# A change to a kernel

A Trainium2 kernel in Tile. Each change is traced through the code before it is run; then its result is given, and at the end why.

## The inputs

From the reference program:

~~~python
D_MODEL = 1024
BATCH = 1
SEQ = 256
DEPTH = 2
DEC_BATCH = 8
DEC_SEQ = 4
PAST_LEN = 2048
PAGE_SIZE = 128
HEAD_DIM = 64
A_WIDTH = D_MODEL // 2
N_HEADS = A_WIDTH // HEAD_DIM
DECAY_LORA = max(32, int(round(1.8 * D_MODEL ** 0.5 / 32)) * 32)
AAA_LORA = max(32, int(round(1.8 * D_MODEL ** 0.5 / 32)) * 32)
GATE_LORA = max(32, int(round(0.6 * D_MODEL ** 0.8 / 32)) * 32)
A_PROJ = 3 * A_WIDTH + DECAY_LORA + AAA_LORA + GATE_LORA
A_SPLITS = (A_WIDTH, 2 * A_WIDTH, 3 * A_WIDTH, 3 * A_WIDTH + DECAY_LORA, 3 * A_WIDTH + DECAY_LORA + AAA_LORA)
GN_EPS = 64e-5
POOL_WINDOWS = (2, 4, 8, 16)
N_POOL_GROUPS = len(POOL_WINDOWS)
B_WIDTH = D_MODEL // 2
POOL_GW = B_WIDTH // N_POOL_GROUPS
POOL_HIST = max(POOL_WINDOWS) - 1
P_TOTAL = A_PROJ + B_WIDTH
D_FF = 256 * ((8 * D_MODEL // 3 + 255) // 256)
N_SUB = 3
NORM_EPS = 1e-6
kernel_name = "rwkv7_pool_gated_hybrid_step"
_drawn_inputs = setup_inputs
def setup_inputs(seed: int = 0) -> dict:
    key = jax.random.key(seed)
    ks = iter(jax.random.split(key, 48))
    def nrm(shape, scale):
        return jax.random.normal(next(ks), shape, jnp.float32) * scale
    D = D_MODEL
    return {
        "x_prompt": nrm((BATCH, SEQ, D), 1.0),
        "x_sample": nrm((DEC_BATCH, DEC_SEQ, D), 1.0),
        "state_wkv": nrm((DEPTH, DEC_BATCH, N_HEADS, HEAD_DIM, HEAD_DIM), 0.3),
        "state_shift": nrm((DEPTH, DEC_BATCH, 1, A_PROJ), 1.0),
        "state_pool": nrm((DEPTH, DEC_BATCH, POOL_HIST, B_WIDTH), 1.0),
        "c_prompt": nrm((BATCH, D), 1.0),
        "c_sample": nrm((DEC_BATCH, D), 1.0),
        "norm_g": 1.0 + nrm((DEPTH, N_SUB, D), 0.05),
        "w_mod": nrm((DEPTH, D, 3 * N_SUB * D), 0.5 * D ** -0.5),
        "b_mod": nrm((DEPTH, 3 * N_SUB * D), 0.02),
        "w_ffn_in": nrm((DEPTH, 2, D, 2 * D_FF), D ** -0.5),
        "w_ffn_out": nrm((DEPTH, 2, D_FF, D), D_FF ** -0.5),
        "w_in": nrm((DEPTH, D, P_TOTAL), D ** -0.5),
        "mu_shift": jax.random.uniform(next(ks), (DEPTH, A_PROJ), jnp.float32),
        "w0": -1.0 + nrm((DEPTH, A_WIDTH), 1.0),
        "w2": nrm((DEPTH, DECAY_LORA, A_WIDTH), DECAY_LORA ** -0.5),
        "a0": nrm((DEPTH, A_WIDTH), 0.5),
        "a2": nrm((DEPTH, AAA_LORA, A_WIDTH), AAA_LORA ** -0.5),
        "g2": nrm((DEPTH, GATE_LORA, A_WIDTH), GATE_LORA ** -0.5),
        "k_k": 0.85 + nrm((DEPTH, A_WIDTH), 0.05),
        "k_a": 1.0 + nrm((DEPTH, A_WIDTH), 0.05),
        "r_k": nrm((DEPTH, N_HEADS, HEAD_DIM), 0.1),
        "ln_x_w": 1.0 + nrm((DEPTH, A_WIDTH), 0.05),
        "ln_x_b": nrm((DEPTH, A_WIDTH), 0.02),
        "w_pool": nrm((DEPTH, N_POOL_GROUPS, POOL_GW, POOL_GW), POOL_GW ** -0.5),
        "pool_scale": 1.0 + nrm((DEPTH, B_WIDTH), 0.1),
        "w_br_a": nrm((DEPTH, A_WIDTH, D), A_WIDTH ** -0.5),
        "w_br_b": nrm((DEPTH, B_WIDTH, D), B_WIDTH ** -0.5),
        "w_gate": nrm((DEPTH, D, 2 * D), D ** -0.5),
        "b_gate": nrm((DEPTH, 2 * D), 0.02),
        "w_out": nrm((DEPTH, D, D), D ** -0.5),
        "final_g": 1.0 + nrm((D,), 0.05),
    }
def setup_inputs(seed=0):
    import zlib
    import numpy as np
    out = dict(_drawn_inputs(seed))
    spreads = {}
    factors = {'ln_x_w': 8.0, 'ln_x_b': 21.539, 'b_gate': 8.0, 'pool_scale': 2.992}
    for name, (base, spread) in spreads.items():
        noise = np.random.default_rng([zlib.crc32(name.encode()), seed]).standard_normal(out[name].shape)
        drawn = base * np.exp(spread * noise) if base else spread * noise
        out[name] = __import__('jax').numpy.asarray(drawn.astype(out[name].dtype))
    for name, factor in factors.items():
        out[name] = (out[name] * factor).astype(out[name].dtype)
    return out
~~~

## The kernel

This version passes the check below. Parts that the changes do not touch are left out, as marked.

~~~python
import math
from contextlib import ExitStack
import numpy as np
import concourse.bass as bass
import concourse.tile as tile
from concourse import mybir
F32 = mybir.dt.float32
F32R = mybir.dt.float32r
AF = mybir.ActivationFunctionType
ALU = mybir.AluOpType
AX = mybir.AxisListType
PSUM = bass.MemoryType.PSUM
P = 128
D = 1024
KD = 8
TP = 256
NB = 8
TS = 4
NS = NB * TS
NT = TP + NS
DEPTH = 2
H = 8
HP = 4
CH = 64
NCH = TP // CH
DFF = 2816
KF = DFF // P
A_PROJ = 1824
NPA = 15
HIST = 15
WINDOWS = (2, 4, 8, 16)
PEXT = HIST + TP + NB * (HIST + TS)
SEXT = 1 + TP + NB * (TS + 1)
NC9 = 1 + NB
GN_EPS = 64e-5
NORM_EPS = 1e-6
C_DECAY = math.exp(-0.5)
IN_TILES = (
    [("la", 12)] + [("k", 4 + i) for i in range(4)] + [("r", i) for i in range(4)]
    + [("v", 8 + i) for i in range(4)] + [("gl", 13), ("gl", 14)]
    + [("pool", 15 + i) for i in range(4)]
)
SLOT = 16
STRIP = 8
def ffn_order(l, f):
    o = [("fi", l, f, m, k) for k in range(KD) for m in (0, KF, 1, KF + 1)]
    for j in range(2, KF):
        for m in (j, KF + j):
            o += [("fi", l, f, m, k) for k in range(KD)]
    o += [("fo", l, f, m, k) for m in range(KD) for k in range(KF)]
    return o
def mixer_order(l):
    o = [("in", l, 0, m, k) for k in range(KD) for m in range(4)]
    o += [("in", l, 0, m, k) for m in range(4, len(IN_TILES)) for k in range(KD)]
    for m in range(KD):
        o += [("ga", l, 0, KD + m, k) for k in range(KD)]
        o += [("bb", l, 0, m, k) for k in range(4)]
    o += [("ga", l, 0, m, k) for m in range(KD) for k in range(KD)]
    o += [("ba", l, 0, m, k) for m in range(KD) for k in range(4)]
    for h in range(2):
        o += [("wo", l, 0, m, k) for k in range(KD) for m in range(4 * h, 4 * h + 4)]
    return o
def weight_order():
    o = []
    for l in range(DEPTH):
        o += ffn_order(l, 0) + mixer_order(l) + ffn_order(l, 1)
    return o
PARAMS = [("norm_g", 24), ("b_mod", 72), ("mu", 15), ("w0", 4), ("a0", 4), ("k_k", 4), ("k_a", 4),
# ... lines 69 to 73 left out
NPAR = _o
CONSTS = [("ident", 128), ("bones", 128), ("cm", 128), ("ones", 128), ("hsel", 32), ("hb", 512),
# ... lines 76 to 81 left out
NCST = _o
def make_consts():
    c = np.zeros((P, NCST), np.float32)
    def put(name, a):
        o, w = COFF[name]
        c[: a.shape[0], o:o + w] = a.reshape(a.shape[0], w)
    p = np.arange(P)
    put("ident", np.eye(P, dtype=np.float32))
    same = (p[:, None] // 64 == p[None, :] // 64).astype(np.float32)
    put("bones", same)
    put("cm", np.eye(P, dtype=np.float32) - same / 64.0)
# ... lines 93 to 101 left out
    s, t = p % 64, np.arange(64)
    put("maskp", np.stack([s[:, None] < t, s[:, None] <= t], 1).astype(np.float32))
    s, t = p % 32, np.arange(32)
    blk = s[:, None] // TS == t // TS
    put("masks", np.stack([blk & (s[:, None] < t), blk & (s[:, None] <= t)], 1).astype(np.float32))
    put("bmask", ((p % 32)[:, None] // TS == np.arange(NB)).astype(np.float32))
    put("id32", ((p % 32)[:, None] == np.arange(32)).astype(np.float32))
    put("sel", ((p % 32)[:, None] == np.arange(NC9)).astype(np.float32))
    sc = np.ones(NT, np.float32)
    sc[0:TP:CH] = 0.0
# ... lines 112 to 115 left out
    put("eps", np.full((P, 1), NORM_EPS, np.float32))
    put("gneps", np.full((P, 1), GN_EPS, np.float32))
    return c
class Kernel:
    def __init__(self, ctx, tc, io):
        self.ctx, self.tc, self.nc, self.io = ctx, tc, tc.nc, io
        self.order = weight_order()
        self.wpos = 0
        self.nstrips = len(self.order) // STRIP
        self.raw, self.hl = {}, {}
        self.next_slot, self.next_split = 0, 0
        self.psn = 0
        self.fill = []
    def pool(self, name, bufs=1, **kw):
        return self.ctx.enter_context(self.tc.tile_pool(name=name, bufs=bufs, **kw))
    def load_slot(self):
        s = self.next_slot
        if s * SLOT >= len(self.order):
            return
        t = self.p_raw.tile([P, SLOT * P], F32, tag="raw", name=f"raw{s}")
        self.nc.sync.dma_start(out=t, in_=self.io["wflat"][s])
        self.raw[s] = t
        self.next_slot += 1
    def split_strip(self):
        j = self.next_split
        if j >= self.nstrips:
            return
        s, o = divmod(j * STRIP, SLOT)
        while self.next_slot <= s:
            self.load_slot()
        src = self.raw[s][:, o * P:(o + STRIP) * P]
        wh = self.p_hl.tile([P, STRIP * P], F32R, tag="wh", name=f"wh{j}")
        wl = self.p_hl.tile([P, STRIP * P], F32R, tag="wl", name=f"wl{j}")
        self.nc.scalar.copy(wh, src)
        self.nc.vector.tensor_tensor(out=wl, in0=src, in1=wh.bitcast(F32), op=ALU.subtract)
        self.hl[j] = (wh, wl)
        self.next_split += 1
        if o + STRIP == SLOT:
            del self.raw[s]
            self.load_slot()
    def weight(self, key):
        assert self.order[self.wpos] == key, (self.order[self.wpos], key)
        j, o = divmod(self.wpos, STRIP)
        while self.next_split <= min(j + self.AHEAD, self.nstrips - 1):
            self.split_strip()
        for x in [x for x in self.hl if x < j]:
            del self.hl[x]
        self.wpos += 1
        wh, wl = self.hl[j]
        return wh[:, o * P:(o + 1) * P], wl[:, o * P:(o + 1) * P]
    def mm3(self, ps, key, xh, xl, start, stop):
        wh, wl = self.weight(key)
        mm = self.nc.tensor.matmul
        mm(ps, wh, xh, start=start, stop=False)
        mm(ps, wh, xl, start=False, stop=False)
        mm(ps, wl, xh, start=False, stop=stop)
    def ps_mm(self):
        return self.p_mm.tile([P, 512], F32, tag="mm", name="psmm")
    def ps_wk(self):
        return self.p_wk.tile([P, 512], F32, tag="wk", name="pswk")
    def ps_any(self):
        self.psn += 1
        return self.ps_mm() if self.psn % 2 else self.ps_wk()
    def cst(self, name, rows=P):
        o, w = COFF[name]
        return self.consts[:rows, o:o + w]
    def par(self, l, name, i=None):
        o, w = POFF[name]
        if i is None:
            return self.params[l][:, o:o + w]
        return self.params[l][:, o + i:o + i + 1]
    def run_fill(self, n=1):
        for _ in range(n):
            while self.fill:
                try:
                    next(self.fill[0])
                    break
                except StopIteration:
                    self.fill.pop(0)
            else:
                return
    def drain_fill(self):
        while self.fill:
            self.run_fill()
    def load_mod(self, l, nb):
        t = []
        for h in range(2):
            m = self.p_raw.tile([P, 4, 512], F32, tag="raw", name=f"modw{l}_{nb}_{h}")
            self.nc.sync.dma_start(out=m, in_=self.io["wmod"][l, nb, h])
            t.append(m)
        return t
    def mod_rows(self, l, nb):
        nc = self.nc
        w = self.load_mod(l, nb)
        ps = self.ps_mm()
        for k in range(KD):
            q = k % 4
            nc.tensor.matmul(ps[32 * q:32 * q + 32, :], self.csilu[:, k, :], w[k // 4][:, k % 4, :],
                             start=(k < 4), stop=(k >= 4))
        rows = self.p_rows.tile([P, 512], F32, tag="rows", name="rows")
        nc.vector.tensor_copy(rows, ps)
        return rows
    def mod_cols(self, l, nb, rows):
        nc = self.nc
        ps = self.ps_mm()
        for j in range(4):
            nc.tensor.matmul(ps[:, 9 * j:9 * j + 9], rows[:, 128 * j:128 * j + 128], self.cst("sel"),
                             start=True, stop=True)
        o = POFF["b_mod"][0] + 4 * nb
        nc.vector.tensor_tensor(
            out=self.mod[l][:, 4 * nb:4 * nb + 4, :], in0=ps[:, 0:36].rearrange("p (j c) -> p j c", j=4),
            in1=self.params[l][:, o:o + 4].unsqueeze(2).to_broadcast([P, 4, NC9]), op=ALU.add)
        if nb % 2 == 0:
            return
        slot = nb // 2
        m = self.mod[l][:, 8 * slot:8 * slot + 8, :]
        if slot in (1, 4, 7):
            g = self.par(l, "norm_g")[:, 8 * (slot // 3):8 * (slot // 3) + 8]
            nc.vector.scalar_tensor_tensor(
                out=m, in0=m, scalar=1.0, in1=g.unsqueeze(2).to_broadcast([P, 8, NC9]),
                op0=ALU.add, op1=ALU.mult)
        elif slot in (2, 8):
            nc.vector.tensor_scalar(m, m, 0.5, None, op0=ALU.mult)
    def mod_stream(self, l, blocks):
        prev = None
        for nb in blocks:
            rows = self.mod_rows(l, nb)
            yield
            if prev is not None:
                self.mod_cols(l, *prev)
                yield
            prev = (nb, rows)
        self.mod_cols(l, *prev)
        yield
    def square(self, k):
        nc = self.nc
        x = self.x[:, k, :]
        if k == 0:
            self.ss = self.p_nrm.tile([P, NT], F32, tag="ss", name="ss")
            nc.gpsimd.tensor_tensor(out=self.ss, in0=x, in1=x, op=ALU.mult)
        elif k < KD - 1:
            t = self.p_nrm.tile([P, NT], F32, tag="sq", name="sq")
            nc.gpsimd.tensor_tensor(out=t, in0=x, in1=x, op=ALU.mult)
            nc.gpsimd.tensor_tensor(out=self.ss, in0=self.ss, in1=t, op=ALU.add)
        else:
            self.sq7 = self.p_nrm.tile([P, NT], F32, tag="sq7", name="sq7")
            nc.scalar.activation(out=self.sq7, in_=x, func=AF.Square)
    def rstd(self):
        nc = self.nc
        ps = self.ps_any()
        nc.tensor.matmul(ps[:, :NT], self.cst("ones"), self.ss, start=True, stop=False)
        nc.tensor.matmul(ps[:, :NT], self.cst("ones"), self.sq7, start=False, stop=True)
        r = self.p_nrm.tile([P, NT], F32, tag="rstd", name="rstd")
        nc.scalar.activation(out=r, in_=ps[:, :NT], func=AF.Sqrt, scale=1.0 / D, bias=self.cst("eps"))
        nc.vector.reciprocal(out=r, in_=r)
        return r
    def bc(self, m):
        return m[:, 1:NC9].unsqueeze(2).to_broadcast([P, NB, TS])
    def smp(self, ap):
        return ap.rearrange("p (b t) -> p b t", b=NB)
    def modnorm(self, l, sub):
        nc = self.nc
        r = self.rstd()
        uh = self.p_u.tile([P, KD, NT], F32R, tag="uh", name="uh")
        ul = self.p_u.tile([P, KD, NT], F32R, tag="ul", name="ul")
        for k in range(KD):
            sh = self.mod[l][:, 8 * (3 * sub) + k, :]
            g1 = self.mod[l][:, 8 * (3 * sub + 1) + k, :]
            t = self.p_nrm.tile([P, NT], F32, tag="xn", name="xn", bufs=2)
# ... lines 285 to 293 left out
    def split(self, src, hi, lo):
        self.nc.scalar.copy(hi, src)
        self.nc.vector.tensor_tensor(out=lo, in0=src, in1=hi.bitcast(F32), op=ALU.subtract)
    def residual(self, l, slot, m, ps):
        nc = self.nc
        x = self.x[:, m, :]
        g = self.mod[l][:, 8 * slot + m, :]
        nc.vector.scalar_tensor_tensor(out=x[:, :TP], in0=ps[:, :TP], scalar=g[:, 0:1], in1=x[:, :TP],
                                       op0=ALU.mult, op1=ALU.add)
        t = self.p_nrm.tile([P, NS], F32, tag="rs", name="rs", bufs=2)
        nc.vector.tensor_tensor(out=self.smp(t), in0=self.smp(ps[:, TP:NT]), in1=self.bc(g), op=ALU.mult)
        nc.vector.tensor_tensor(out=x[:, TP:], in0=x[:, TP:], in1=t, op=ALU.add)
        self.square(m)
    def ffn(self, l, f, nfill):
        nc = self.nc
        uh, ul = self.modnorm(l, 0 if f == 0 else 2)
        with self.tc.tile_pool(name=f"ffn{l}{f}", bufs=1) as ph:
            hh = ph.tile([P, KF, NT], F32R, tag="hh", name="hh")
            hl = ph.tile([P, KF, NT], F32R, tag="hlo", name="hl")
            def gated(j, pg, pu):
                s = ph.tile([P, NT], F32, tag="sg", name="sg", bufs=2)
                nc.scalar.activation(out=s, in_=pg[:, :NT], func=AF.Silu)
                h = ph.tile([P, NT], F32, tag="h", name="h", bufs=2)
                nc.vector.tensor_tensor(out=h, in0=s, in1=pu[:, :NT], op=ALU.mult)
                self.split(h, hh[:, j, :], hl[:, j, :])
            first = [self.ps_any() for _ in range(4)]
            for k in range(KD):
                for i, m in enumerate((0, KF, 1, KF + 1)):
                    self.mm3(first[i][:, :NT], ("fi", l, f, m, k), uh[:, k, :], ul[:, k, :], k == 0, k == KD - 1)
            gated(0, first[0], first[1])
# ... lines 324 to 332 left out
            for m in range(KD):
                ps = self.ps_any()
                for k in range(KF):
                    self.mm3(ps[:, :NT], ("fo", l, f, m, k), hh[:, k, :], hl[:, k, :], k == 0, k == KF - 1)
                self.residual(l, 2 if f == 0 else 8, m, ps)
            self.run_fill(nfill)
    def mixer(self, l):
        nc = self.nc
        tc = self.tc
        V, S, G, T = nc.vector, nc.scalar, nc.gpsimd, nc.tensor
        uh, ul = self.modnorm(l, 1)
        es = ExitStack()
        pl = es.enter_context(tc.tile_pool(name=f"mx{l}", bufs=1))
        def f4(name):
            return pl.tile([P, HP, NT], F32, tag=name, name=name)
        AR = pl.tile([P, HP, NCH, 2, CH], F32, tag="AR", name="AR")
        ARs = pl.tile([P, HP, 2, NS], F32, tag="ARs", name="ARs")
        BKs = pl.tile([P, HP, 2, NS], F32, tag="BKs", name="BKs")
        xk, xv, aa, bv, ex = f4("xk"), f4("xv"), f4("aa"), f4("bv"), f4("ex")
        sgl = pl.tile([P, 2, NT], F32, tag="sgl", name="sgl")
        gam = pl.tile([P, HP, NCH + NB], F32, tag="gam", name="gam")
        t2 = pl.tile([P, KD, NT], F32, tag="t2", name="t2")
        gA = pl.tile([P, KD, NT], F32, tag="gA", name="gA")
        shs = pl.tile([P, NPA, NB], F32, tag="shs", name="shs")
        sho = pl.tile([P, NPA, NC9], F32, tag="sho", name="sho")
        mu1 = pl.tile([P, NPA], F32, tag="mu1", name="mu1")
        ka1 = pl.tile([P, HP], F32, tag="ka1", name="ka1")
        nc.scalar.dma_start(out=shs, in_=self.io["shift"][l])
        V.tensor_scalar(mu1, self.par(l, "mu"), -1.0, 1.0, op0=ALU.mult, op1=ALU.add)
        V.tensor_scalar(ka1, self.par(l, "k_a"), -1.0, 1.0, op0=ALU.mult, op1=ALU.add)
        pe_cm = tc.tile_pool(name=f"mxe{l}", bufs=1)
        pe = pe_cm.__enter__()
        def e4(name):
            return pe.tile([P, HP, NT], F32, tag=name, name=name)
        xr, sig, cs, ep, en = e4("xr"), e4("sig"), e4("cs"), e4("ep"), e4("en")
        lora = pe.tile([P, 512], F32, tag="lora", name="lora")
        wpl = pe.tile([P, 4, P], F32, tag="wpl", name="wpl")
        nc.scalar.dma_start(out=lora, in_=self.io["lora"][l])
        nc.scalar.dma_start(out=wpl, in_=self.io["wpool"][l])
        xla = pe.tile([P, NT], F32, tag="xla", name="xla")
        th = pe.tile([64, NT], F32, tag="th", name="th")
        poolo = pe.tile([P, 4, NC9, HIST], F32, tag="poolo", name="poolo")
        def shifted(i, ps, dst):
            ext = pe.tile([P, SEXT], F32, tag="ext", name="ext", bufs=3)
# ... lines 377 to 389 left out
        def pooled(g, ps):
            w = WINDOWS[g]
            px = pe.tile([P, PEXT], F32, tag="px", name="px", bufs=2)
            pxs = px[:, HIST + TP:].rearrange("p (b t) -> p b t", b=NB)
            G.memset(px[:, 0:HIST], 0.0)
            nc.scalar.dma_start(out=poolo[:, g, 1:, :], in_=self.io["poolh"][l][:, g])
            G.tensor_copy(pxs[:, :, 0:HIST], poolo[:, g, 1:, :])
            S.copy(px[:, HIST:HIST + TP], ps[:, :TP])
            S.copy(pxs[:, :, HIST:], self.smp(ps[:, TP:NT]))
            cur, d = px, 1
            while d < w:
                nx = pe.tile([P, PEXT], F32, tag="pw", name="pw", bufs=2)
# ... lines 402 to 404 left out
            dd = pe.tile([P, NT], F32, tag="dd", name="dd", bufs=2)
# ... lines 406 to 416 left out
        def pool_out(g, dd):
            ps = self.ps_mm()
            T.matmul(ps[:, :NT], wpl[:, g, :], dd, start=True, stop=True)
            yb = pe.tile([P, NT], F32, tag="yb", name="yb", bufs=2)
            S.activation(out=yb, in_=ps[:, :NT], func=AF.Copy, scale=self.par(l, "pool_scale", g))
            self.split(yb, ybh[:, g, :], ybl[:, g, :])
        def lora_mm(which):
            for j in range(4):
                ps = self.ps_wk()
                rows = slice(0, 64) if which == "w" else slice(64, 128)
                rhs = th if which == "w" else xla[64:128, :]
                T.matmul(ps[:, :NT], lora[rows, 128 * j:128 * j + 128], rhs, start=True, stop=True)
                dst, b = (sig, "w0") if which == "w" else (aa, "a0")
                S.activation(out=dst[:, j, :], in_=ps[:, :NT], func=AF.Sigmoid, bias=self.par(l, b, j))
        dds = {}
        def project(m, ps):
            name, i = IN_TILES[m]
            if name == "la":
                shifted(i, ps, xla)
                S.activation(out=th, in_=xla[0:64, :], func=AF.Tanh)
            elif name in "krv":
                shifted(i, ps, {"k": xk, "r": xr, "v": xv}[name][:, i % 4, :])
            elif name == "gl":
                shifted(i, ps, sgl[:, i - 13, :])
                S.activation(out=sgl[:, i - 13, :], in_=sgl[:, i - 13, :], func=AF.Sigmoid)
            else:
                dds[i - 15] = pooled(i - 15, ps)
        def strip_in(m):
            ps = self.ps_mm()
            for k in range(KD):
                self.mm3(ps[:, :NT], ("in", l, 0, m, k), uh[:, k, :], ul[:, k, :], k == 0, k == KD - 1)
            project(m, ps)
        def st_decay():
            for j in range(HP):
                V.tensor_tensor_scan(out=cs[:, j, :], data0=self.cst("scan"), data1=sig[:, j, :], initial=0.0,
                                     op0=ALU.mult, op1=ALU.add)
            S.activation(out=en, in_=cs, func=AF.Exp, scale=C_DECAY)
            S.activation(out=ep, in_=cs, func=AF.Exp, scale=-C_DECAY)
            V.tensor_tensor(out=ex, in0=cs, in1=sig, op=ALU.subtract)
            S.activation(out=ex, in_=ex, func=AF.Exp, scale=-C_DECAY)
            V.tensor_copy(gam[:, :, 0:NCH], ep[:, :, CH - 1:TP:CH])
            V.tensor_copy(gam[:, :, NCH:], ep[:, :, TP + TS - 1:NT:TS])
        kk = cs
        def st_kk():
# ... lines 461 to 467 left out
            rn = pe.tile([8, NT], F32, tag="rn", name="rn")
# ... lines 469 to 475 left out
        def st_k():
            for j in range(HP):
                S.activation(out=sig[:, j, :], in_=aa[:, j, :], func=AF.Identity,
                             scale=self.par(l, "k_a", j), bias=ka1[:, j:j + 1])
            V.tensor_tensor(out=xk, in0=xk, in1=sig, op=ALU.mult)
        def st_ab():
            V.tensor_tensor(out=aa, in0=aa, in1=kk, op=ALU.mult)
            V.scalar_tensor_tensor(out=ex, in0=kk, scalar=-1.0, in1=ex, op0=ALU.mult, op1=ALU.mult)
            for j in range(HP):
                G.tensor_copy(AR[:, j, :, 0, :], ex[:, j, :TP].rearrange("p (c t) -> p c t", c=NCH))
            G.tensor_copy(ARs[:, :, 0, :], ex[:, :, TP:])
            V.tensor_tensor(out=aa, in0=aa, in1=en, op=ALU.mult)
        def st_bonus():
            for j in range(HP):
                V.scalar_tensor_tensor(out=sig[:, j, :], in0=xr[:, j, :], scalar=self.par(l, "r_k", j),
                                       in1=xk[:, j, :], op0=ALU.mult, op1=ALU.mult)
                ps = self.ps_wk()
                T.matmul(ps[:, :NT], self.cst("bones"), sig[:, j, :], start=True, stop=True)
                V.tensor_tensor(out=bv[:, j, :], in0=xv[:, j, :], in1=ps[:, :NT], op=ALU.mult)
        def st_rk():
            V.tensor_tensor(out=xk, in0=xk, in1=en, op=ALU.mult)
            for j in range(HP):
                V.tensor_tensor(out=AR[:, j, :, 1, :], in0=xr[:, j, :TP].rearrange("p (c t) -> p c t", c=NCH),
                                in1=ep[:, j, :TP].rearrange("p (c t) -> p c t", c=NCH), op=ALU.mult)
            V.tensor_tensor(out=ARs[:, :, 1, :], in0=xr[:, :, TP:], in1=ep[:, :, TP:], op=ALU.mult)
            G.tensor_copy(BKs[:, :, 0, :], aa[:, :, TP:])
            G.tensor_copy(BKs[:, :, 1, :], xk[:, :, TP:])
# ... lines 503 to 526 left out
        ybh = pe.tile([P, 4, NT], F32R, tag="en", name="ybh")
        ybl = pe.tile([P, 4, NT], F32R, tag="ep", name="ybl")
# ... lines 529 to 532 left out
        def gate_b():
            for m in range(KD):
# ... lines 535 to 539 left out
                gb = pe.tile([P, NT], F32, tag="gb", name="gb", bufs=2)
# ... lines 541 to 550 left out
        def gate_a():
            for m in range(KD):
                ps = self.ps_mm()
                for k in range(KD):
                    self.mm3(ps[:, :NT], ("ga", l, 0, m, k), uh[:, k, :], ul[:, k, :], k == 0, k == KD - 1)
                    if k == 3:
                        yield
                S.activation(out=gA[:, m, :], in_=ps[:, :NT], func=AF.Sigmoid, bias=self.par(l, "b_gate", m))
                yield
        for _ in gate_b():
# ... lines 561 to 564 left out
        pw_cm = tc.tile_pool(name=f"mxw{l}", bufs=1)
        pw = pw_cm.__enter__()
        tm = {n: pw.tile([P, 2, 512], F32, tag=f"tm{n}", name=f"tm{n}") for n in "ABKV"}
        MB = pw.tile([P, 2, 2, HP, 2, CH], F32, tag="MB", name="MB")
        MK = pw.tile([P, 2, 2, HP, 2, CH], F32, tag="MK", name="MK")
        UV = pw.tile([P, HP, 64], F32, tag="UV", name="UV")
        BKT = pw.tile([P, HP, 64], F32, tag="BKT", name="BKT")
        BKhs = pw.tile([P, HP, 2, NS], F32, tag="BKhs", name="BKhs")
        SCs = pw.tile([P, HP, 2, NS], F32, tag="SCs", name="SCs")
        AS = pw.tile([P, HP, 64], F32, tag="AS", name="AS")
        Xs = pw.tile([P, HP, 64], F32, tag="Xs", name="Xs")
        Gs = pw.tile([P, HP, NS], F32, tag="Gs", name="Gs")
        Mc = pw.tile([P, 16, 32], F32, tag="Mc", name="Mc")
        Gc = pw.tile([P, 16, 32], F32, tag="Gc", name="Gc")
        Tc = pw.tile([P, 16, 32], F32, tag="Tc", name="Tc")
# ... lines 580 to 594 left out
        ps = self.ps_wk()
# ... lines 596 to 609 left out
        def substitute():
            for s in range(31):
                n = 31 - s
                sh = pw.tile([P, 16, 32], F32, tag="sh", name="sh", bufs=2)
                V.stream_shuffle(sh[:, :, :n], Mc[:, :, s + 1:], [s] * 32)
                V.tensor_tensor(out=sh[:, :, :n], in0=sh[:, :, :n],
                                in1=Gc[:, :, s:s + 1].to_broadcast([P, 16, n]), op=ALU.mult)
                V.tensor_tensor(out=Gc[:, :, s + 1:], in0=Gc[:, :, s + 1:], in1=sh[:, :, :n], op=ALU.add)
                yield
        def substitute_s():
            g5 = Gs.rearrange("p h (b t) -> p h b t", b=NB)
            for s in range(TS - 1):
                sh = pw.tile([P, 16, 32], F32, tag="sh", name="sh", bufs=2)[:, :HP, :]
                V.stream_shuffle(sh, SCs[:, :, 0, :], [TS * (p // TS) + s for p in range(32)])
                s5 = sh.rearrange("p h (b t) -> p h b t", b=NB)
                n = TS - 1 - s
                V.tensor_tensor(out=s5[:, :, :, s + 1:], in0=s5[:, :, :, s + 1:],
                                in1=g5[:, :, :, s:s + 1].to_broadcast([P, HP, NB, n]), op=ALU.mult)
                V.tensor_tensor(out=g5[:, :, :, s + 1:], in0=g5[:, :, :, s + 1:], in1=s5[:, :, :, s + 1:], op=ALU.add)
        sub = substitute()
        def steps(n):
            for _ in range(n):
                next(sub, None)
# ... lines 633 to 658 left out
        AT, BT, KT, VT = (tm[n] for n in "ABKV")
        ps = self.ps_wk()
# ... lines 661 to 666 left out
        ps = self.ps_wk()
# ... lines 668 to 678 left out
        for hp in range(HP):
            s0 = pw.tile([P, NB, 64], F32, tag="s0", name="s0", bufs=2)
# ... lines 681 to 686 left out
            ms = pw.tile([P, NB, 64], F32, tag="ms", name="ms", bufs=2)
# ... lines 688 to 691 left out
        ps = self.ps_wk()
# ... lines 693 to 701 left out
        self.run_fill()
        ps = self.ps_wk()
        for hp in range(HP):
            for e in range(2):
# ... lines 706 to 712 left out
        Ysb = pl.tile([P, HP, NT], F32, tag="xk", name="Y")
        ps = self.ps_wk()
        for hp in range(HP):
            for e in range(2):
                r = slice(64 * e, 64 * e + 64)
                T.matmul(ps[r, 32 * hp:32 * hp + 32], UV[r, hp, :], SCs[r, hp, 1, :], start=True, stop=False)
                r2 = slice(64 * e + 32, 64 * e + 64)
                T.matmul(ps[r, 32 * hp:32 * hp + 32], AS[r2, hp, :], self.cst("ident")[r2, r2], start=False, stop=True)
        S.copy(Ysb[:, :, TP:], ps[:, 0:128].rearrange("p (h t) -> p h t", h=HP))
        for hp in range(HP):
            s0 = pw.tile([P, NB, 64], F32, tag="s0", name="s0", bufs=2)
            nc.scalar.dma_start(out=s0, in_=self.io["wkv"][l][:, hp])
            uv = pw.tile([P, NB, 64], F32, tag="ms", name="ms", bufs=2)
            G.tensor_tensor(out=uv, in0=UV[:, hp, :].unsqueeze(1).to_broadcast([P, NB, 64]), in1=bm, op=ALU.mult)
            G.tensor_tensor(out=s0, in0=s0, in1=gam[:, hp, NCH:].unsqueeze(2).to_broadcast([P, NB, 64]), op=ALU.mult)
            ps = self.ps_wk()
            for e in range(2):
                r = slice(64 * e, 64 * e + 64)
                T.matmul(ps[r, :], BKT[r, hp, :], uv[r].rearrange("p b v -> p (b v)"), start=True, stop=True)
            V.tensor_tensor(out=s0, in0=s0, in1=ps.rearrange("p (b v) -> p b v", b=NB), op=ALU.add)
            nc.sync.dma_start(out=self.io["o_wkvs"][l][:, hp], in_=s0)
            steps(2)
            self.run_fill()
        for i in range(2):
            ps = self.ps_wk()
            for h in range(H):
                hp, e = divmod(h, 2)
# ... lines 740 to 750 left out
        O1 = pw.tile([P, 16, 32], F32, tag="sh", name="O1", bufs=2)
        ps = self.ps_wk()
        for i in range(2):
            for e in range(2):
# ... lines 755 to 765 left out
        for q in range(2):
            r, r2 = slice(64 * q, 64 * q + 32), slice(64 * q + 32, 64 * q + 64)
            G.tensor_copy(G64[r, :, :, :, 0, 0:32].rearrange("p i e h t -> p (i e h) t"), Gc[r])
            G.tensor_copy(G64[r2, :, :, :, 0, 32:64].rearrange("p i e h t -> p (i e h) t"), Gc[r2])
        ps = self.ps_wk()
        for u in range(16):
            for q in range(2):
# ... lines 773 to 779 left out
        WT = pl.tile([P, 2, HP, 2, CH], F32, tag="aa", name="WT")
        for q in range(2):
            ps = self.ps_wk()
            r = slice(64 * q, 64 * q + 64)
            for hp in range(HP):
# ... lines 785 to 790 left out
        UT = pl.tile([P, 2, 512], F32, tag="ex", name="UT")
        Sbd = {c: pw.tile([P, HP, 128], F32, tag=("Mc", "Tc", "Gc")[c - 1], name=f"S{c}") for c in range(1, NCH)}
        Sfin = pw.tile([P, HP, 64], F32, tag="Sf", name="Sf")
        for c in range(1, NCH):
            G.memset(Sbd[c], 0.0)
        for c in range(NCH):
            i, q = divmod(c, 2)
            r = slice(64 * q, 64 * q + 64)
            if q == 0:
                ups = self.ps_wk()
                for h in range(H):
                    hp, e = divmod(h, 2)
                    for qq in range(2):
                        rr = slice(64 * qq, 64 * qq + 64)
                        T.matmul(ups[rr, 64 * h:64 * h + 64], G64[rr, i, e, hp, 0, :], X1[rr, i, e, hp, 0, :],
                                 start=(h == 0), stop=(c + qq == 0 and h == H - 1))
            pps = self.ps_wk()
            for h in range(H):
                hp, e = divmod(h, 2)
                T.matmul(pps[64 * e:64 * e + 64, 64 * hp:64 * hp + 64], KT[r, i, 64 * h:64 * h + 64],
                         VT[r, i, 64 * h:64 * h + 64], start=(hp == 0), stop=False)
            if c:
                for hp in range(HP):
                    T.matmul(ups[r, 128 * hp:128 * hp + 128], WT[:, q, hp, i, :], Sbd[c][:, hp, :],
                             start=False, stop=(hp == HP - 1))
                sg = pw.tile([P, HP, 64], F32, tag="Sg", name="Sg")
                for e in range(2):
# ... lines 818 to 823 left out
            for h in range(H):
                hp, e = divmod(h, 2)
                T.matmul(pps[64 * e:64 * e + 64, 64 * hp:64 * hp + 64], BT[r, i, 64 * h:64 * h + 64],
                         UT[r, i, 64 * h:64 * h + 64], start=False, stop=(hp == HP - 1))
            p3 = pps[:, 0:256].rearrange("p (h v) -> p h v", h=HP)
            for e in range(2):
                re = slice(64 * e, 64 * e + 64)
                dst = Sbd[c + 1][re, :, 64 * e:64 * e + 64] if c + 1 < NCH else Sfin[re]
                if c:
                    V.tensor_tensor(out=dst, in0=sg[re], in1=p3[re], op=ALU.add)
                else:
                    V.tensor_copy(dst, p3[re])
            self.run_fill()
        nc.sync.dma_start(out=self.io["o_wkvp"][l], in_=Sfin)
        Yv = Ysb[:, :, :TP].rearrange("p h (i q t) -> p h i q t", i=2, q=2)
        for q in range(2):
            ps = self.ps_wk()
            r = slice(64 * q, 64 * q + 64)
            n = 0
            for i in range(2):
                c = 2 * i + q
                for hp in range(HP):
                    o = 128 * hp + 64 * i
                    for e in range(2):
                        h = 2 * hp + e
                        d = ps[64 * e:64 * e + 64, o:o + 64]
                        T.matmul(d, VT[r, i, 64 * h:64 * h + 64], MK[r, i, e, hp, 1, :],
                                 start=(n == 0), stop=False)
                        T.matmul(d, UT[r, i, 64 * h:64 * h + 64], MB[r, i, e, hp, 1, :],
                                 start=False, stop=(i == 1 and hp == HP - 1 and c == 0))
                    n += 1
            for i in range(2):
                c = 2 * i + q
                if c:
                    for hp in range(HP):
                        o = 128 * hp + 64 * i
                        T.matmul(ps[:, o:o + 64], Sbd[c][:, hp, :], AR[:, hp, c, 1, :],
                                 start=False, stop=(i == 1 and hp == HP - 1))
            S.copy(Yv[:, :, :, q, :], ps.rearrange("p (h i t) -> p h i t", h=HP, i=2))
            self.run_fill()
        pw_cm.__exit__(None, None, None)
        pt_cm = tc.tile_pool(name=f"mxt{l}", bufs=1)
        pt = pt_cm.__enter__()
        g2a = pt.tile([P, 512], F32, tag="g2a", name="g2a")
        g2b = pt.tile([32, 512], F32, tag="g2b", name="g2b")
        nc.scalar.dma_start(out=g2a, in_=self.io["g2a"][l])
        nc.scalar.dma_start(out=g2b, in_=self.io["g2b"][l])
        yw = pt.tile([P, HP, NT], F32, tag="yw", name="yw")
        sq = pt.tile([P, HP, NT], F32, tag="ysq", name="ysq")
        for j in range(HP):
            ps = self.ps_wk()
            T.matmul(ps[:, :NT], self.cst("cm"), Ysb[:, j, :], start=True, stop=True)
            S.activation(out=sq[:, j, :], in_=ps[:, :NT], func=AF.Square)
            V.tensor_scalar(yw[:, j, :], ps[:, :NT], self.par(l, "ln_w", j), None, op0=ALU.mult)
        self.run_fill()
        ps = self.ps_wk()
        for j in range(HP):
            T.matmul(ps[:8, :NT], self.cst("hsel")[:, 8 * j:8 * j + 8], sq[:, j, :], start=(j == 0), stop=(j == HP - 1))
        rn = pt.tile([8, NT], F32, tag="yrn", name="yrn")
# ... lines 883 to 887 left out
        yah = pt.tile([P, HP, NT], F32R, tag="yah", name="yah")
        yal = pt.tile([P, HP, NT], F32R, tag="yal", name="yal")
        for j in range(HP):
            ps = self.ps_wk()
            T.matmul(ps[:, :NT], self.cst("hb", 8)[:, 128 * j:128 * j + 128], rn, start=True, stop=True)
            pg = self.ps_wk()
            T.matmul(pg[:, :NT], g2a[:, 128 * j:128 * j + 128], sgl[:, 0, :], start=True, stop=False)
            T.matmul(pg[:, :NT], g2b[:, 128 * j:128 * j + 128], sgl[0:32, 1, :], start=False, stop=True)
            V.tensor_tensor(out=yw[:, j, :], in0=yw[:, j, :], in1=ps[:, :NT], op=ALU.mult)
            V.scalar_tensor_tensor(out=yw[:, j, :], in0=yw[:, j, :], scalar=self.par(l, "ln_b", j), in1=bv[:, j, :],
                                   op0=ALU.add, op1=ALU.add)
            V.tensor_tensor(out=yw[:, j, :], in0=yw[:, j, :], in1=pg[:, :NT], op=ALU.mult)
            self.split(yw[:, j, :], yah[:, j, :], yal[:, j, :])
        mh = self.p_u.tile([P, KD, NT], F32R, tag="uh", name="mh")
        ml = self.p_u.tile([P, KD, NT], F32R, tag="ul", name="ml")
        for m in range(KD):
            ps = self.ps_mm()
            for k in range(4):
                self.mm3(ps[:, :NT], ("ba", l, 0, m, k), yah[:, k, :], yal[:, k, :], k == 0, k == 3)
            V.tensor_tensor(out=gA[:, m, :], in0=gA[:, m, :], in1=ps[:, :NT], op=ALU.mult)
            V.tensor_tensor(out=gA[:, m, :], in0=gA[:, m, :], in1=t2[:, m, :], op=ALU.add)
            self.split(gA[:, m, :], mh[:, m, :], ml[:, m, :])
        for hf in range(2):
            pss = [self.ps_mm() if hf == 0 else self.ps_wk() for _ in range(4)]
            for k in range(KD):
                for i in range(4):
                    self.mm3(pss[i][:, :NT], ("wo", l, 0, 4 * hf + i, k), mh[:, k, :], ml[:, k, :], k == 0, k == KD - 1)
            for i in range(4):
                self.residual(l, 5, 4 * hf + i, pss[i])
        pt_cm.__exit__(None, None, None)
        es.close()
    def run(self):
        nc, io = self.nc, self.io
        self.AHEAD = 1
        p_c = self.pool("const")
        self.p_raw = self.pool("raw", bufs=3)
        self.p_hl = self.pool("hl", bufs=2)
        self.p_rows = self.pool("rows", bufs=2)
        self.p_nrm = self.pool("nrm", bufs=1)
        self.p_u = self.pool("u", bufs=1)
        self.p_mm = self.pool("psmm", bufs=4, space=PSUM)
        self.p_wk = self.pool("pswk", bufs=4, space=PSUM)
        self.consts = p_c.tile([P, NCST], F32, name="consts")
        nc.scalar.dma_start(out=self.consts, in_=io["consts"])
        cc = p_c.tile([P, KD, NC9], F32, name="cc")
        nc.scalar.dma_start(out=cc, in_=io["c"])
        self.x = p_c.tile([P, KD, NT], F32, name="x")
        nc.scalar.dma_start(out=self.x, in_=io["x"])
        self.params, self.mod = [], []
        for l in range(DEPTH):
            t = p_c.tile([P, NPAR], F32, name=f"par{l}")
            nc.scalar.dma_start(out=t, in_=io["params"][l])
            self.params.append(t)
            self.mod.append(p_c.tile([P, 72, NC9], F32, name=f"mod{l}"))
        fg = p_c.tile([P, KD], F32, name="fg")
        nc.scalar.dma_start(out=fg, in_=io["final_g"])
        self.csilu = p_c.tile([P, KD, 32], F32, name="csilu")
        nc.vector.memset(self.csilu, 0.0)
        nc.scalar.activation(out=self.csilu[:, :, :NC9], in_=cc, func=AF.Silu)
        for k in range(KD):
            self.square(k)
        for _ in self.mod_stream(0, range(0, 4)):
            pass
        for _ in self.mod_stream(0, range(4, 18)):
            pass
        for l in range(DEPTH):
            if l + 1 < DEPTH:
                self.fill = [self.mod_stream(l + 1, range(0, 18))]
            self.ffn(l, 0, 6)
            self.mixer(l)
            self.drain_fill()
            self.ffn(l, 1, 6)
        r = self.rstd()
        yo = self.p_u.tile([P, KD, NT], F32, tag="uh", name="yo")
        for k in range(KD):
            nc.vector.tensor_tensor(out=yo[:, k, :], in0=self.x[:, k, :], in1=r, op=ALU.mult)
            nc.vector.tensor_scalar(yo[:, k, :], yo[:, k, :], fg[:, k:k + 1], None, op0=ALU.mult)
            if k % 4 == 3:
                nc.sync.dma_start(out=io["o_y"][:, k - 3:k + 1], in_=yo[:, k - 3:k + 1, :])
        assert self.wpos == len(self.order)
def colmajor(a, n):
    b = np.zeros(n * P, np.float32)
    b[: a.size] = a.ravel()
    return b.reshape(n, P).T
def pack(inp):
    d = {k: np.asarray(v) for k, v in inp.items()}
    f = np.float32
    o = {}
    x = np.concatenate([d["x_prompt"].reshape(TP, D), d["x_sample"].reshape(NS, D)], 0)
    o["x"] = x.T.reshape(KD, P, NT).transpose(1, 0, 2)
    c = np.concatenate([d["c_prompt"], d["c_sample"]], 0)
    o["c"] = c.T.reshape(KD, P, NC9).transpose(1, 0, 2)
    o["consts"] = make_consts()
    win = np.zeros((DEPTH, D, 19 * P), f)
    win[:, :, :A_PROJ] = d["w_in"][:, :, :A_PROJ]
    win[:, :, NPA * P:] = d["w_in"][:, :, A_PROJ:]
    src = {"fi": lambda l, f_: d["w_ffn_in"][l, f_], "fo": lambda l, f_: d["w_ffn_out"][l, f_],
           "in": lambda l, f_: win[l], "ga": lambda l, f_: d["w_gate"][l],
           "ba": lambda l, f_: d["w_br_a"][l], "bb": lambda l, f_: d["w_br_b"][l],
           "wo": lambda l, f_: d["w_out"][l]}
    order = weight_order()
    wf = np.empty((len(order) // SLOT, P, SLOT, P), f)
    for n, (name, l, f_, m, k) in enumerate(order):
        if name == "in":
            m = IN_TILES[m][1]
        wf[n // SLOT, :, n % SLOT] = src[name](l, f_)[k * P:(k + 1) * P, m * P:(m + 1) * P]
    o["wflat"] = wf.reshape(len(order) // SLOT, P, SLOT * P)
    wm = d["w_mod"].reshape(DEPTH, 2, 4, P, 18, 512)
    o["wmod"] = wm.transpose(0, 4, 1, 3, 2, 5)
    par = np.zeros((DEPTH, P, NPAR), f)
    names = {"norm_g": "norm_g", "b_mod": "b_mod", "mu": "mu_shift", "w0": "w0", "a0": "a0", "k_k": "k_k", "k_a": "k_a",
             "r_k": "r_k", "ln_w": "ln_x_w", "ln_b": "ln_x_b", "pool_scale": "pool_scale", "b_gate": "b_gate"}
    for l in range(DEPTH):
        for n, (off, w) in POFF.items():
            par[l, :, off:off + w] = colmajor(d[names[n]][l], w)
    o["params"] = par
    o["final_g"] = colmajor(d["final_g"], KD)
    o["lora"] = np.concatenate([d["w2"], d["a2"]], 1)
    o["g2a"] = d["g2"][:, :P]
    o["g2b"] = d["g2"][:, P:]
    o["wpool"] = d["w_pool"].transpose(0, 2, 1, 3)
    sh = np.zeros((DEPTH, NB, NPA * P), f)
    sh[:, :, :A_PROJ] = d["state_shift"][:, :, 0]
    o["shift"] = sh.reshape(DEPTH, NB, NPA, P).transpose(0, 3, 2, 1)
    ph = d["state_pool"].reshape(DEPTH, NB, HIST, 4, P)
    o["poolh"] = ph.transpose(0, 4, 3, 1, 2)
    st = d["state_wkv"].reshape(DEPTH, NB, HP, 2, 64, 64)
    o["wkv"] = st.transpose(0, 3, 5, 2, 1, 4).reshape(DEPTH, P, HP, NB, 64)
    return {k: np.ascontiguousarray(v) for k, v in o.items()}
OUTS = {"o_y": (P, KD, NT), "o_wkvp": (DEPTH, P, HP, 64), "o_wkvs": (DEPTH, P, HP, NB, 64),
        "o_shift": (DEPTH, P, NPA, NC9), "o_pool": (DEPTH, P, 4, NC9, HIST)}
def unpack(r):
    y = r["o_y"].transpose(1, 0, 2).reshape(D, NT).T
    yp = np.ascontiguousarray(y[:TP]).reshape(1, TP, D)
    ys = np.ascontiguousarray(y[TP:]).reshape(NB, TS, D)
    wp = r["o_wkvp"].reshape(DEPTH, 2, 64, HP, 64).transpose(0, 3, 1, 4, 2).reshape(DEPTH, 1, H, 64, 64)
    ws = r["o_wkvs"].reshape(DEPTH, 2, 64, HP, NB, 64).transpose(0, 4, 3, 1, 5, 2).reshape(DEPTH, NB, H, 64, 64)
    sh = r["o_shift"].transpose(0, 3, 2, 1).reshape(DEPTH, NC9, NPA * P)[:, :, :A_PROJ]
    po = r["o_pool"].transpose(0, 3, 4, 2, 1).reshape(DEPTH, NC9, HIST, 4 * P)
    return (yp, ys, np.ascontiguousarray(wp), np.ascontiguousarray(sh[:, 0:1])[:, :, None, :],
            np.ascontiguousarray(po[:, 0:1]), np.ascontiguousarray(ws),
            np.ascontiguousarray(sh[:, 1:])[:, :, None, :], np.ascontiguousarray(po[:, 1:]))
def kernel(**inputs):
    import concourse.bacc as bacc
    from concourse.bass_utils import run_bass_kernel_spmd
    arrays = pack(inputs)
    nc = bacc.Bacc("TRN2", target_bir_lowering=False, num_devices=1)
    io = {}
    for name, a in arrays.items():
        io[name] = nc.dram_tensor(f"in_{name}", a.shape, F32, kind="ExternalInput").ap()
    for name, shape in OUTS.items():
        io[name] = nc.dram_tensor(name, shape, F32, kind="ExternalOutput").ap()
    with tile.TileContext(nc) as tc, ExitStack() as ctx:
        with tc.manual_schedule():
            Kernel(ctx, tc, io).run()
    r = run_bass_kernel_spmd(nc, [{f"in_{k}": v for k, v in arrays.items()}], core_ids=[0])
    return unpack(r.results[0])
~~~

## The check

Each version is built for the chip and then run in the instruction-level simulator with its race detector on. The run must end, and the outputs must be finite and agree with the reference within bounds. A version can fail by a data race, a semaphore race, a deadlock, NaN or inf, wrong values, a read of memory that it has not written, or a refusal by the build. The simulator fills memory that was never written with NaN and refuses most reads of bytes that still belong to an earlier tile. Tile gives a tile its slot at its first write; tiles of one tag take their slots in the order in which the code first writes them, while other ready work may be reordered; a deadlock over slots is found when the kernel is built.

## Change 1, to the kernel above

~~~diff
--- before.py
+++ after.py
@@ -40,8 +40,8 @@
     + [("v", 8 + i) for i in range(4)] + [("gl", 13), ("gl", 14)]
     + [("pool", 15 + i) for i in range(4)]
 )
-SLOT = 16
-STRIP = 8
+SLOT = 8
+STRIP = 4
 def ffn_order(l, f):
     o = [("fi", l, f, m, k) for k in range(KD) for m in (0, KF, 1, KF + 1)]
     for j in range(2, KF):
@@ -125,6 +125,7 @@
         self.raw, self.hl = {}, {}
         self.next_slot, self.next_split = 0, 0
         self.psn = 0
+        self.last = None
         self.fill = []
     def pool(self, name, bufs=1, **kw):
         return self.ctx.enter_context(self.tc.tile_pool(name=name, bufs=bufs, **kw))
@@ -165,10 +166,12 @@
         return wh[:, o * P:(o + 1) * P], wl[:, o * P:(o + 1) * P]
     def mm3(self, ps, key, xh, xl, start, stop):
         wh, wl = self.weight(key)
-        mm = self.nc.tensor.matmul
-        mm(ps, wh, xh, start=start, stop=False)
-        mm(ps, wh, xl, start=False, stop=False)
-        mm(ps, wl, xh, start=False, stop=stop)
+        for n, (w, x) in enumerate(((wh, xh), (wh, xl), (wl, xh))):
+            if self.last is None:
+                self.last = self.nc.tensor.matmul(ps, w, x, start=start, stop=False)
+                continue
+            with self.tc.issue_after(self.last.ins):
+                self.last = self.nc.tensor.matmul(ps, w, x, start=start and n == 0, stop=stop and n == 2)
     def ps_mm(self):
         return self.p_mm.tile([P, 512], F32, tag="mm", name="psmm")
     def ps_wk(self):
@@ -199,9 +202,9 @@
             self.run_fill()
     def load_mod(self, l, nb):
         t = []
-        for h in range(2):
-            m = self.p_raw.tile([P, 4, 512], F32, tag="raw", name=f"modw{l}_{nb}_{h}")
-            self.nc.sync.dma_start(out=m, in_=self.io["wmod"][l, nb, h])
+        for h in range(4):
+            m = self.p_mw.tile([P, 2, 512], F32, tag="modw", name=f"modw{l}_{nb}_{h}")
+            self.nc.sync.dma_start(out=m, in_=self.io["wmod"][l, nb, :, 2 * h:2 * h + 2])
             t.append(m)
         return t
     def mod_rows(self, l, nb):
@@ -210,7 +213,7 @@
         ps = self.ps_mm()
         for k in range(KD):
             q = k % 4
-            nc.tensor.matmul(ps[32 * q:32 * q + 32, :], self.csilu[:, k, :], w[k // 4][:, k % 4, :],
+            nc.tensor.matmul(ps[32 * q:32 * q + 32, :], self.csilu[:, k, :], w[k // 2][:, k % 2, :],
                              start=(k < 4), stop=(k >= 4))
         rows = self.p_rows.tile([P, 512], F32, tag="rows", name="rows")
         nc.vector.tensor_copy(rows, ps)
@@ -918,11 +921,12 @@
         es.close()
     def run(self):
         nc, io = self.nc, self.io
-        self.AHEAD = 1
+        self.AHEAD = 0
         p_c = self.pool("const")
-        self.p_raw = self.pool("raw", bufs=3)
-        self.p_hl = self.pool("hl", bufs=2)
-        self.p_rows = self.pool("rows", bufs=2)
+        self.p_raw = self.pool("raw", bufs=4)
+        self.p_mw = self.pool("modw", bufs=2)
+        self.p_hl = self.pool("hl", bufs=4)
+        self.p_rows = self.pool("rows", bufs=1)
         self.p_nrm = self.pool("nrm", bufs=1)
         self.p_u = self.pool("u", bufs=1)
         self.p_mm = self.pool("psmm", bufs=4, space=PSUM)
@@ -992,8 +996,8 @@
             m = IN_TILES[m][1]
         wf[n // SLOT, :, n % SLOT] = src[name](l, f_)[k * P:(k + 1) * P, m * P:(m + 1) * P]
     o["wflat"] = wf.reshape(len(order) // SLOT, P, SLOT * P)
-    wm = d["w_mod"].reshape(DEPTH, 2, 4, P, 18, 512)
-    o["wmod"] = wm.transpose(0, 4, 1, 3, 2, 5)
+    wm = d["w_mod"].reshape(DEPTH, KD, P, 18, 512)
+    o["wmod"] = wm.transpose(0, 3, 2, 1, 4)
     par = np.zeros((DEPTH, P, NPAR), f)
     names = {"norm_g": "norm_g", "b_mod": "b_mod", "mu": "mu_shift", "w0": "w0", "a0": "a0", "k_k": "k_k", "k_a": "k_a",
              "r_k": "r_k", "ln_w": "ln_x_w", "ln_b": "ln_x_b", "pool_scale": "pool_scale", "b_gate": "b_gate"}
@@ -1038,7 +1042,6 @@
     for name, shape in OUTS.items():
         io[name] = nc.dram_tensor(name, shape, F32, kind="ExternalOutput").ap()
     with tile.TileContext(nc) as tc, ExitStack() as ctx:
-        with tc.manual_schedule():
-            Kernel(ctx, tc, io).run()
+        Kernel(ctx, tc, io).run()
     r = run_bass_kernel_spmd(nc, [{f"in_{k}": v for k, v in arrays.items()}], core_ids=[0])
     return unpack(r.results[0])
~~~

### Trace

1. The diff, in order.
- `SLOT` 16→8, `STRIP` 8→4: `raw` becomes 4096 B, `wh` and `wl` 2048 B.
- `self.last` starts as None.
- `mm3` issues three matmuls, each under `issue_after(self.last.ins)`.
- `load_mod` makes four [P,2,512] tiles, tag `modw`.
- `mod_rows` indexes `w[k // 2][:, k % 2, :]`.
- `AHEAD` 1→0; `raw` bufs 4, `modw` bufs 2, `hl` bufs 4, `rows` bufs 1.
- `wmod` is packed in a new layout.
- `manual_schedule` goes, so ready work may be reordered.

2. Is the new `wmod` indexed correctly? Reshape (DEPTH,KD,P,18,512), transposed (0,3,2,1,4), gives (DEPTH,18,P,KD,512). The view `[l, nb, :, 2h:2h+2]` is [P,2,512], matching the tile. For k=0 it is w[0][:,0], for k=5 w[2][:,1] (row block 5), for k=7 w[3][:,1]. Each is row block k, and `csilu[:, k, :]` matches.

3. Strip arithmetic. The passing reshape already has whole slots of 16, so 8 and 4 divide as well. At wpos 0, j=0, and `while self.next_split <= 0` splits strip 0 and loads slot 0. Strip 1 has o=4, and 4+4==8 deletes raw[0] and loads slot 1. At wpos 4, strip 1 is split and hl[0] is dropped. The last strip is `nstrips - 1`, and `load_slot` returns past the end. Every `wh` is written before its matmul.

4. Space per partition: `raw` 3×8192=24576 becomes 4×4096+2×4096=24576. `hl` 2×2×4096=16384 becomes 2×4×2048=16384. `rows` 4096 becomes 2048. The named pools shrink by 2048 B.

5. `mm3` flags. The first call issues n=0 with `start=start, stop=False`, then n=1 and n=2 go through the other branch with start False. Later calls give start only at n=0 and stop only at n=2. Flags equal the old ones. The chain puts all `mm3` matmuls in code order on TensorE; edges point backwards, so by themselves they make no cycle.

6. Can reordering break groups that share a bank with one start? Example: `pps` uses `start=(hp == 0)` for each half, and other columns have start False. The Trainium skill's page on PSUM says a start clears bits for the bank × quadrants, so a start moved behind another column's first write would matter. Tile tracks dependencies per bank within a tensor and keeps TensorE pairs in queue order, so these stay in code order. `mod_rows` has one group per quadrant, start at k<4 and stop at k+4 on the same bytes. That closes.

7. `modw`: four tiles are loaded before any matmul, with two slots. Does h=2 block for ever? It waits for h=0's readers, matmuls k=0 and k=1, which need only h=0, `csilu` and a bank. With reordering allowed these run first, then h=2 takes the slot, and likewise h=3 after k=2,3. Closes, provided the `mm` bank is obtainable.

8. `rows` with one slot. `mod_stream` does `rows = self.mod_rows(l, nb)`, yields, and only then `self.mod_cols(l, *prev)`. The copy into rows(nb) needs rows(nb-1) released, and its last readers are the matmuls of `mod_cols(prev)`, later in code. At startup: rows(0) copied; ps(1) written and held; cols(0) takes a second `mm` bank and reads rows(0); rows(0) is released; rows(1) is copied. Two of four banks are enough, so startup up to nb=17 closes.

9. Between yields, however, main code can take `mm` banks. Number the fill steps n: 1 is rows(0), 2 is rows(1), 3 is cols(0), 4 is rows(2), 5 is cols(1), 6 is rows(3), ending with 36 = cols(17). At each even n up to 34, ps(nb) keeps an `mm` bank until a cols(prev) that has not yet been written in code. `ffn` ends with `self.run_fill(nfill)`, nfill=6; the printed part of layer 0's `ffn` leaves n=6 if its omitted lines take no fill. There ps(3) is held and cols(2) is pending.

10. Does any main section need all four `mm` banks? Yes, in `mixer`: `pss = [self.ps_mm() if hf == 0 else self.ps_wk() for _ in range(4)]`, with k outside and i inside. At k=0, pss[0], pss[1], pss[2] take three banks. pss[3] needs the fourth, held by ps(nb). That bank is freed by the copy into rows(nb), which waits for rows(nb-1), which waits for cols(nb-1). The output bank of cols(nb-1) has tag `mm` and stands after pss[3] in code, so it cannot be first written before pss[3]. pss[0] cannot finish either: its k=1 matmul stands behind pss[3]'s k=0 matmul in the `issue_after` chain. The cycle closes whenever n is even and at most 34 at this point.

11. Which n holds there? Visible `run_fill` calls in `mixer`: one before the AS section, four in the wkv loop, four over chunks, two for Y, one after `cm`, 12 in all. `gate_a` yields sixteen times, and the lines that start or drive it are left out, as are other possible fills. `drain_fill` after `mixer` suggests that steps may remain. So the parity at `wo` is not proved by printed lines. The opening of `mixer_order` also interleaves four `in` tiles over k; their bank tags are left out. If they are all `ps_mm`, n=6 meets the same cycle earlier.

12. Other banks. `first` in `ffn` uses `ps_any`, two `mm` and two `wk`, so one held bank is harmless. `strip_in`, `gate_a` and `ba` hold one `mm` at a time. In layer 1 the fill holds no `mod_stream`, so no `ps(nb)` hold exists.

13. Weighing. Data layout, strips, flags and space close. The single `rows` slot turns the software pipeline of `mod_stream` into one that keeps an `mm` bank across a yield, and the `wo` section wants all four under a forced matmul order. The printed facts leave an even step after `ffn` and two ways to meet the cycle; only the hidden count could avert it. The forecast is a slot deadlock found by the build, with a pass as the alternative if the count is odd or the fill is exhausted.

Verdict before the run: it deadlocks (chance of passing: 42 in 100).

### Result

The version deadlocked.

~~~text
DeadlockException: Deadlock detected!
Tile ext_3490 (needed by I-3491, InstMemset from kernel.py::381) is waiting for a slot of tag 'ext' (without tag= or offset=, a tile's tag is its name) of pool 'mxe0' (bufs=3); all of that tag's slots are held by ext_3459, ext_3470, ext_3480.
Tile px_4240 (needed by I-4241, InstMemset from kernel.py::397) is waiting for a slot of tag 'px' (without tag= or offset=, a tile's tag is its name) of pool 'mxe0' (bufs=2); all of that tag's slots are held by px_4132, px_4182.
Tile wh136_3391 (needed by I-3393, InstTensorCopy from kernel.py::150) is waiting for a slot of tag 'wh' of pool 'hl' (bufs=4); all of that tag's slots are held by wh132_3323, wh133_3339, wh134_3357, wh135_3373.
Tile raw72_3578 (needed by I-3579, InstDMACopy from kernel.py::137) is waiting for a slot of tag 'raw' of pool 'raw' (bufs=4); all of that tag's slots are held by raw68_3377, raw69_3411, raw70_3445, raw71_3521.
Tile psmm_3322 (needed by I-3336, InstMatmult from kernel.py::174) is waiting for a slot of tag 'mm' of pool 'psmm' (bufs=4); all of that tag's slots are held by psmm_3206, psmm_3319, psmm_3320, psmm_3321.
Tile rows_3215 (needed by I-3216, InstTensorCopy from kernel.py::219) is waiting for a slot of tag 'rows' (without tag= or offset=, a tile's tag is its name) of pool 'rows' (bufs=1); all of that tag's slots are held by rows_3190.
Tile modw1_4_2_5494 (needed by I-5495, InstDMACopy from kernel.py::207) is waiting for a slot of tag 'modw' of pool 'modw' (bufs=2); all of that tag's slots are held by modw1_4_0_5490, modw1_4_1_5492.
If the tiles on a line above must be live at the same time, raise bufs= for their tag or give some of them another tag.
  line 1044, in kernel: with tile.TileContext(nc) as tc, ExitStack() as ctx:
~~~

## Trying a fix

Step 11 names the cycle at the opening of mixer: psmm_3322 is its fourth output, psmm_3206 the held mod_rows bank, and rows_3215 waits for rows_3190. The single rows slot set by change 1 is the fault; mod_stream needs two.

~~~diff
--- before.py
+++ after.py
@@ -927,5 +927,5 @@
         self.p_mw = self.pool("modw", bufs=2)
         self.p_hl = self.pool("hl", bufs=4)
-        self.p_rows = self.pool("rows", bufs=1)
+        self.p_rows = self.pool("rows", bufs=2)
         self.p_nrm = self.pool("nrm", bufs=1)
         self.p_u = self.pool("u", bufs=1)
~~~

With two slots, the copy into rows(nb) waits only for mod_cols(nb-2), which is already written in code, so ps(nb) frees its bank before mixer or wo asks for four. The named pools return to their former total. The two modw slots still rely on reordering, but mod_rows can consume each pair by itself. Left-out lines and reordered work could hide another fault; a pass is likely. Chance of passing: 87 in 100.

The patched version passed the check.

The pass confirms that the second `rows` slot cures the fault and that two `modw` slots suffice. It gives up the change's saving of 2048 B per partition in `rows` and adds no order. "mod_stream needs two" is too wide: run to its end at startup, the stream closes with one slot, as step 8 shows. The second slot is needed because the stream is left suspended while the mixer asks for all four `mm` slots. "waits only for mod_cols(nb-2)" holds for the slot alone: the copy also waits for the matmuls of its own `mod_rows`. No other printed place needs the same mend. The patched version was not run on a chip.

## Why change 1 failed

Tile's slot rule, given with the check, decides this: a tile gets its slot at its first write, and tiles of one tag are first written in code order. A wait for a slot whose last reader itself needs a later tile of an exhausted tag can therefore close a cycle. Before the change, `bufs=2` gave each block the slot of the block two earlier, whose `mod_cols` was already written, so the accumulator's bank came free.

On a chip. The build stops while the instructions are being ordered, so no program exists and nothing reaches a chip.

The trace in hindsight. The forecast was right. Steps 8 to 11 decided it; step 10 worked the cycle out at `wo`, and the message meets it earlier, at the mixer's opening, as step 11 allowed with "n=6 meets the same cycle earlier". Step 1 puts each matmul of `mm3` under `issue_after`; the very first has no predecessor and is issued without it. Steps 9 and 11 rested on left-out lines: whether `ffn` takes other fills, and which tags the opening tiles use. The result bears out the `mm` tags at the opening and a held bank there. Whether `wo` would also have stuck was not run. The patched version keeps four `mm` tiles there, and the stream still takes from that tag, but its copy no longer waits for a `mod_cols` that is not yet written.

To carry over. When a pool feeding a generator that yields between producer and consumer is cut to one buffer, check whether the producer writes block n+1 before block n's consumer is written, and which PSUM slot it then holds. Compare that with any section that needs all slots of the same tag at once and cannot finish and release its tiles one by one. Here the `issue_after` chain prevents that.
